# A change to a kernel

A Trainium2 kernel in raw Bass. Each change is traced through the code before it is run; then its result is given, and at the end why.

## The inputs

From the reference program:

~~~python
D_MODEL = 1024
BATCH = 1
SEQ = 256
DEPTH = 2
MLA_HEADS = 8
MLA_NOPE = 64
MLA_ROPE = 32
MLA_QK = MLA_NOPE + MLA_ROPE
MLA_V = 64
MLA_Q_RANK = 384
MLA_KV_RANK = 256
ROPE_BASE = 10000.0
Q_BLOCK = 128
GLA_HEADS = 4
GLA_DK = 64
GLA_DV = 128
GLA_GATE_RANK = 16
GLA_TAU = 16.0
GLA_CHUNK = 64
S5_CH = 512
S5_GROUP = 16
S5_GROUPS = S5_CH // S5_GROUP
S5_STATE = 64
S5_DT_MIN = 0.001
S5_DT_MAX = 0.1
N_BRANCH = 3
BRANCH_W = 512
D_FF = 4 * D_MODEL
EPS = 1e-6
IN_SIZES = (MLA_Q_RANK, MLA_KV_RANK, MLA_ROPE,
            GLA_HEADS * GLA_DK, GLA_HEADS * GLA_DK, GLA_HEADS * GLA_DV, GLA_GATE_RANK, GLA_HEADS * GLA_DV,
            S5_CH,
            N_BRANCH * D_MODEL)
D_IN = sum(IN_SIZES)
DEPTH_2 = 1
HEAD_DIM = 64
HEADS_PER_GROUP = 8
DILATED_GROUPS = ((128, 1), (512, 4), (2048, 16))
N_GROUPS = len(DILATED_GROUPS)
N_ATTN_HEADS = N_GROUPS * HEADS_PER_GROUP
ATTN_W = N_ATTN_HEADS * HEAD_DIM
ATTN_OUT_W = HEADS_PER_GROUP * HEAD_DIM
BLOCK = 128
RMS_EPS = 1e-6
def setup_inputs(seed=0):
    out = dict(first_inputs(seed))
    for name, value in second_inputs(seed + 1).items():
        if name != "x":
            out[name + "_2"] = value
    return out
def setup_inputs(seed=0):
    import zlib
    import numpy as np
    out = dict(_drawn_inputs(seed))
    spreads = {}
    factors = {'mla_q_norm_g': 8.0,
     'mla_kv_norm_g': 8.0,
     'mla_q_head_g': 8.0,
     'mla_k_head_g': 8.0,
     'gla_b_gate': 2.752,
     'gla_out_g': 5.876,
     's5_lam_re': 64.0,
     's5_b_re': 3.423,
     's5_b_im': 3.375,
     's5_c_re': 3.444,
     's5_c_im': 3.448,
     's5_b_glu': 48.772,
     'gate_b': 8.0,
     'rel_bias_table_2': 8.005,
     'b_glu_2': 18.075,
     'b_dw_2': 9.731,
     'b_conv_ln_2': 18.719,
     'b_conv_out_2': 12.407,
     'g_post_ffn_2': 8.524,
     'g_pre_mix_2': 6.216,
     'g_conv_ln_2': 6.663,
     'g_post_mix_2': 7.252}
    for name, (base, spread) in spreads.items():
        noise = np.random.default_rng([zlib.crc32(name.encode()), seed]).standard_normal(out[name].shape)
        drawn = base * np.exp(spread * noise) if base else spread * noise
        out[name] = __import__('jax').numpy.asarray(drawn.astype(out[name].dtype))
    for name, factor in factors.items():
        out[name] = (out[name] * factor).astype(out[name].dtype)
    return out
~~~

## The kernel

This version passes the check below. Parts that the changes do not touch are left out, as marked.

~~~python
import numpy as np
P = 128
T = 256
NT = T // P
DM = 1024
KD = DM // P
DEPTH = 2
HEADS, NOPE, ROPE, VD = 8, 64, 32, 64
QK = NOPE + ROPE
QR, KVR = 384, 256
GH, GDK, GDV, GRANK, CHUNK = 4, 64, 128, 16, 64
S5C, S5G, S5I, S5N = 512, 32, 16, 64
# ... lines 13 to 19 left out
C_GK = C_GQ + GH * GDK
C_GV = C_GK + GH * GDK
# ... lines 22 to 84 left out
        self.s, self.per, self.base = s, per, base
    def __call__(self, l, k):
        return self.per * l + k + self.base
def gate_tile(i):
# ... lines 89 to 95 stand in the diff
    s += [("s5_w_glu", 0, 4, 256 * i, 256) for i in range(2)]
    s += [("mla_w_ukv", 0, 2, 512 * i, 512) for i in range(2)]
    s += [("w_br_s5", 0, 4, 256 * i, 256) for i in range(4)]
    s += gates[16:20]
# ... lines 100 to 104 left out
    down = [[("w_ff2", P * (2 * c + i), 1, 0, DM) for i in range(2)] for c in range(FF // 256)]
# ... lines 106 to 109 left out
def build(nc, A, consts_dram, oneh_dram, where, out_dram, scratch):
# ... lines 111 to 118 left out
    NS = len(SLABS)
# ... lines 120 to 124 left out
    U_Z, U_GV, U_GATE, U_GG, U_UQ, U_GLU, U_QS, U_UKV, U_KS, U_GATE0, U_FF = 0, 10, 12, 20, 21, 25, 27, 31, 37, 41, 45
    def gate_use(u):
        return U_GATE + u if u < 8 else U_GATE0 + u - 8
    NU = U_FF + NCH
    PG_BANKS = 3
    ctx = ExitStack()
    with ctx:
        def sb(name, shape, dt=f32, c=ctx):
            return c.enter_context(nc.sbuf_tensor(name, shape, dt))
        def sem(name):
            return ctx.enter_context(nc.semaphore(name))
# ... lines 136 to 138 left out
        h_hi = sb("h_hi", [P, KD, T], f32r)
        h_lo = sb("h_lo", [P, KD, T], f32r)
        sq = sb("sq", [P, KD, T])
# ... lines 142 to 145 left out
        rs = sb("rs", [P, 2 * T])
# ... lines 147 to 197 left out
        ps = ctx.enter_context(nc.psum_tensor("ps", [P, 8 * 512], f32))
        def bank(i):
            return ps[:, 512 * i:512 * i + 512]
        def pair(i):
            return bank(i).rearrange("p (a t) -> p a t", a=2)
        PG = [bank(i) for i in range(PG_BANKS)]
        PY = bank(3)
        PA = [bank(4 + i) for i in range(4)]
        PAall = ps[:, 2048:4096]
# ... lines 207 to 209 left out
        used = sig("used", NS, 1)
        evac = sig("evac", NU, 1)
# ... lines 212 to 224 left out
        hf_ok = sig("hf_ok", 3)
        hh_ok = sig("hh_ok", 3)
        hl_ok = sig("hl_ok", 3)
# ... lines 228 to 283 left out
        x_end = sig("x_end", 1, 1)
# ... lines 285 to 291 left out
            return cols[p0:p1, at:at + 1]
        def slab_w(i, part):
            w, r0, kt, c0, n = SLABS[i]
            return part[i % RING][:, 0:kt * n].rearrange("p (k n) -> p k n", k=kt)
# ... lines 296 to 303 stand in the diff
        k2 = sb("k2", [P, 12, T], c=second)
        v2 = sb("v2", [P, NT, ATTN_W], c=second)
        BB = sb("BB", [P, 24, 2 * P], c=second)
        Up = sb("Up", [P, KD, CONVW - 1 + T], c=second)
        CA = sb("CA", [P, KD, T], c=second)
        G2 = sb("G2", [P, 2 * KD, T], c=second)
        o2_hi = sb("o2_hi", [P, 4, T], f32r, c=second)
        o2_lo = sb("o2_lo", [P, 4, T], f32r, c=second)
        Sb = [sb(f"Sb{i}", [P, 768], c=second) for i in range(2)]
        PT2 = [sb(f"PT2{i}", [P, 768], c=second) for i in range(2)]
        wc = sb("wc", [P, KD, CONVW], c=second)
        nb2 = sb("nb2", [P, 16], c=second)
        st2 = sb("st2", [P, 64], c=second)
# ... lines 317 to 335 left out
        mx2_ok = sig("mx2_ok", 0)
        p2_ex = sig("p2_ex", 0)
        p2_ok = sig("p2_ok", 0)
        pt2_ps = sig("pt2_ps", 0)
        pt2_ok = sig("pt2_ok", 0)
        pv2_ps = sig("pv2_ps", 0)
        o2h_ok = sig("o2h_ok", 0)
        o2l_ok = sig("o2l_ok", 0)
        conv_ok = sig("conv_ok", 0)
        mu_ps = sig("mu_ps", 0)
        mu_ok = sig("mu_ok", 0)
        xc_ok = sig("xc_ok", 0)
        lsq_ok = sig("lsq_ok", 0)
        ln_ps = sig("ln_ps", 0)
        ln_rs = sig("ln_rs", 0)
        lnf_ok = sig("lnf_ok", 0)
        lnb_ok = sig("lnb_ok", 0)
        ao_ok = sig("ao_ok", 0)
        co_ok = sig("co_ok", 0)
# ... lines 355 to 364 left out
        def col2(name, i=0):
            at = ROWS2[name][0] + i
            return cols[:, at:at + 1]
# ... lines 368 to 376 left out
        S_AT, PT_AT = 2048, 3072
        def o2_ps(pr):
            return reverse(PY[:, 0:T].rearrange("p (n c) -> p n c", c=P))
        def sp_second(sp):
            for i in range(N2):
# ... lines 382 to 389 left out
                if i == 2:
                    sp.wait_ge(x_end.s, x_end(L, 0))
                    sp.dma_start(oneh, oneh_dram[:, 0:384]).then_inc(tab_in.s, 16)
                    sp.dma_start(tabl, oneh_dram[:, 384:408]).then_inc(tab_in.s, 16)
                    sp.wait_ge(tab_in.s, 32)
# ... lines 395 to 397 left out
                    sp.dma_start(wdw, A["w_dw_2"][0]).then_inc(tab_in.s, 16)
                if i == 10:
                    sp.wait_ge(brow_ok.s, 1)
                    sp.dma_start(scratch, brow).then_inc(brow_out.s, 16)
                    sp.wait_ge(brow_out.s, 16)
                    band = bass.AP(scratch.tensor, 0, [[1, P], [384, 24], [1, 2 * P]])
                    sp.dma_start(BB[:, :, :], band).then_inc(bb_in.s, 16)
            sp.wait_ge(fin_ok.s, 1)
            sp.dma_start(out_dram[0].rearrange("(b p) n -> p b n", p=P), out_v).then_inc(stored.s, 16)
            sp.wait_ge(stored.s, 16)
        def pool_second(pool):
            for i in range(N2):
                _, _, kt, _, n = SL2[i]
                pool.wait_ge(hi_done.s, hi_done(L, i + 1))
                pool.wait_ge(used.s, used(L, max(i - RING + 1, 0)))
                nc.gpsimd.tensor_tensor(out=w_lo[i % RING][:, 0:kt * n], in0=raw[i % RING][:, 0:kt * n],
                                        in1=w_hi[i % RING][:, 0:kt * n], op=ALU.subtract).then_inc(lo_done.s, 1)
        def act_second(act):
# ... lines 416 to 418 left out
            def link(ins):
                step[0] += 1
                ins.then_inc(step2_a.s, 1)
                act.wait_ge(step2_a.s, step[0])
            def prep(upto):
                while ready[0] < min(upto, N2):
                    i = ready[0]
                    _, _, kt, _, n = SL2[i]
                    act.wait_ge(loaded[i % RING].s, loaded[i % RING](L, 16 * (i // RING + 1)))
                    act.wait_ge(used.s, used(L, max(i - RING + 1, 0)))
                    A_(w_hi[i % RING][:, 0:kt * n], raw[i % RING][:, 0:kt * n], ACT.Copy).then_inc(hi_done.s, 1)
                    ready[0] += 1
            def evacuate(u, last, writes):
                prep(last + RING)
                act.wait_ge(used.s, used(L, last + 1))
                for n, (o, i, f, kw) in enumerate(writes):
                    ins = A_(o, i, f, **kw)
                    if n == len(writes) - 1:
                        ins.then_inc(evac.s, 1)
            def rms(src, n, dst, eps="eps"):
                act.preload_act_table_set("natural_log_exp_and_others")
                link(A_(dst, src, ACT.Ln, scale=1.0 / n, bias=C(eps)))
                return A_(dst, dst, ACT.Exp, scale=-0.5)
            def pre_norm(k, slab):
                A_(sq[:, :, :], xT[:, :, :], ACT.Square).then_inc(sq_ok.s, 1)
                prep(slab)
                act.wait_ge(ss_ok.s, ss_ok(L, k))
                rms(PA[0][:, 0:T], DM, rs[:, 0:T]).then_inc(rs_ok.s, 1)
                act.wait_ge(hf_ok.s, hf_ok(L, 1 if k == 1 else 4))
                A_(h_hi[:, :, :], sq[:, :, :], ACT.Copy).then_inc(hh_ok.s, 1)
            def post_norm(k):
                A_(sq[:, :, :], PAall.rearrange("p (a t) -> p a t", t=T), ACT.Square).then_inc(post_sq.s, 1)
                act.wait_ge(post_ss.s, k)
                rms(PY[:, 0:T], DM, rs[:, 0:T]).then_inc(post_rs.s, 1)
            act.wait_ge(x_end.s, x_end(L, 0))
            pre_norm(1, 2)
            act.wait_ge(cols2_ok.s, 1)
            for j in range(KD):
# ... lines 457 to 459 left out
                evacuate(V_GLU + j, J_GLU + 2 * j + 1, [
                    (fr[:, j % 2, 0, :], b[:, 0, :], ACT.Identity, dict(bias=col2("b_glu", j))),
                    (fr[:, j % 2, 1, :], b[:, 1, :], ACT.Tanh, dict(scale=0.5, bias=nb2[:, j:j + 1]))])
            act.wait_ge(cols2_ok.s, 2)
            for r, (V0, J0, dst) in enumerate(((V_Q, J_Q, q2), (V_K, J_K, k2))):
                for u in range(6):
                    src = PG[(V0 + u) % 3].rearrange("p (n c) -> p n c", c=P)
                    d = dst[:, 2 * u:2 * u + 2, :].rearrange("p a t -> p (a t)").rearrange("p (n c) -> p n c", c=P)
                    evacuate(V0 + u, J0 + 2 * u + 1, [(d, src if r else reverse(src), ACT.Copy, {})])
# ... lines 469 to 498 stand in the diff
            A_(sq[:, :, :], CA[:, :, :], ACT.Square).then_inc(lsq_ok.s, 1)
            act.wait_ge(ln_ps.s, 1)
            rms(PY[:, 0:T], DM, rs[:, 0:T], "eps_ln").then_inc(ln_rs.s, 1)
            prep(J_CO + 2)
            act.wait_ge(lnf_ok.s, 1)
            for j in range(KD):
                A_(sq[:, j, :], CA[:, j, :], ACT.Tanh, scale=0.5, bias=nb2[:, 8 + j:9 + j])
            for j in range(KD):
                ins = A_(CA[:, j, :], CA[:, j, :], ACT.Identity, bias=col2("b_conv_ln", j))
# ... lines 508 to 513 stand in the diff
            prep(J_FF + 2)
            act.wait_ge(used.s, used(L, J_MO + KD))
            post_norm(1)
            act.wait_ge(post_ok.s, 1)
            pre_norm(2, J_FF + 2)
            for c in range(NC2):
                if c >= 2:
                    act.wait_ge(ff2_ok.s, c - 1)
                u = V_FF + 2 * c
# ... lines 523 to 529 left out
            act.wait_ge(used.s, used(L, N2))
            post_norm(2)
        def dve_second(dve):
            V = nc.vector
            step = [0]
            def link(ins):
                step[0] += 1
                ins.then_inc(step2_d.s, 1)
                dve.wait_ge(step2_d.s, step[0])
            def tt(out, a, b, op):
                return V.tensor_tensor(out=out, in0=a, in1=b, op=op)
            def stt(out, a, s, b, op0, op1):
                return V.scalar_tensor_tensor(out=out, in0=a, scalar=s, in1=b, op0=op0, op1=op1)
            def pre_norm(k, gain):
                dve.wait_ge(rs_ok.s, rs_ok(L, k))
                for j in range(KD):
                    ins = stt(sq[:, j, :], xT[:, j, :], col2(gain, j), rs[:, 0:T], ALU.mult, ALU.mult)
                ins.then_inc(hf_ok.s, 1)
                f = 1 if k == 1 else 4
                dve.wait_ge(hh_ok.s, hh_ok(L, f))
                tt(h_lo[:, :, :], sq[:, :, :], h_hi[:, :, :], ALU.subtract).then_inc(hl_ok.s, 1)
                dve.wait_ge(hl_ok.s, hl_ok(L, f))
# ... lines 552 to 563 left out
            V.tensor_scalar(nb2[:, 8:16], cols[:, a:a + 8], 0.5, None, ALU.mult).then_inc(cols2_ok.s, 1)
# ... lines 565 to 572 left out
            for j in range(KD):
                dve.wait_ge(evac.s, evac(L, V_GLU + j + 1))
                stt(Up[:, j, CONVW - 1:], fr[:, j % 2, 1, :], 1.0, fr[:, j % 2, 0, :], ALU.add, ALU.mult)\
                    .then_inc(glu_ok.s, 1)
            dve.wait_ge(glu_ok.s, KD)
            for j in range(KD):
                link(V.tensor_scalar(CA[:, j, :], Up[:, j, 0:T], wc[:, j, 0:1], None, ALU.mult))
            for k in range(1, CONVW):
                for j in range(KD):
                    ins = stt(CA[:, j, :], Up[:, j, k:k + T], wc[:, j, k:k + 1], CA[:, j, :], ALU.mult, ALU.add)
                link(ins)
# ... lines 584 to 589 stand in the diff
                h = n // 2
                dve.wait_ge(s2_ps.s, n + 1)
                S3 = ps[:, S_AT:S_AT + 3 * w].rearrange("p (g k) -> p g k", g=3)
                bias = BB[:, :, :].rearrange("p (g h) k -> p h g k", g=3)[:, h, :, 2 * P - w:2 * P]
                dst = Sb[b][:, 0:3 * w].rearrange("p (g k) -> p g k", g=3)
                stt(dst, S3, 0.125, bias, ALU.mult, ALU.add).then_inc(s2_rd.s, 1)
                dve.wait_ge(s2_rd.s, n + 1)
                link(V.tensor_reduce(st2[:, b:b + 1], Sb[b][:, 0:3 * w], AX.X, ALU.max))
                V.tensor_scalar(st2[:, 2 + n:3 + n], st2[:, b:b + 1], -1.0, None, ALU.mult).then_inc(mx2_ok.s, 1)
            def normalise(n):
                w = 3 * P * (n % 2 + 1)
                dve.wait_ge(p2_ex.s, n + 1)
                link(V.reciprocal(st2[:, 40 + n:41 + n], st2[:, 20 + n:21 + n]))
                V.tensor_scalar(Sb[n % 2][:, 0:w], Sb[n % 2][:, 0:w], st2[:, 40 + n:41 + n], None, ALU.mult)\
                    .then_inc(p2_ok.s, 1)
            def pair_lo(pr):
                dve.wait_ge(o2h_ok.s, pr + 1)
                o3 = [x[:, pr, :].rearrange("p (n c) -> p n c", c=P) for x in (o2_lo, o2_hi)]
                tt(o3[0], o2_ps(pr), o3[1], ALU.subtract).then_inc(o2l_ok.s, 1)
# ... lines 609 to 645 stand in the diff
            dve.wait_ge(hl_ok.s, hl_ok(L, 3))
            post_norm(1, "g_post_mix")
            pre_norm(2, "g_pre_ffn")
            for c in range(NC2):
                th, gt, up_ = ffb[c % 2]
                dve.wait_ge(evac.s, evac(L, V_FF + 2 * c + 2))
                if c >= 2:
                    dve.wait_ge(used.s, used(L, down2_at(c - 2) + 2))
                link(stt(gt, th, 1.0, gt, ALU.add, ALU.mult))
                link(tt(gt, gt, up_, ALU.mult))
                link(V.tensor_scalar(f_hi[c % 2][:, :, :], gt, 0.5, None, ALU.mult))
                stt(f_lo[c % 2][:, :, :], gt, 0.5, f_hi[c % 2][:, :, :], ALU.mult, ALU.subtract).then_inc(ff2_ok.s, 1)
            post_norm(2, "g_post_ffn")
            dve.wait_ge(fin_ps.s, 1)
            V.tensor_copy(sq[:, :, :].rearrange("p a t -> p (a t)"), PAall).then_inc(fin_ok.s, 1)
        def pe_second(pe):
            MM = nc.tensor.matmul
            ones = C("ones")
            def split_mm(out, w, x, first_k, last_k, skip=False):
                MM(out, w[0], x[0], start=first_k, stop=False, skip_group_check=skip)
                MM(out, w[0], x[1], start=False, stop=False, skip_group_check=skip)
                return MM(out, w[1], x[0], start=False, stop=last_k, skip_group_check=skip)
            def weights(i):
                pe.wait_ge(lo_done.s, lo_done(L, i + 1))
                return slab2(i, w_hi), slab2(i, w_lo)
            def free(u):
                pe.wait_ge(evac.s, evac(L, max(u - PG_BANKS + 1, 0)))
            def product(i, out, c0, x_hi, x_lo):
                wh, wl = weights(i)
                kt = SL2[i][2]
                for k in range(kt):
# ... lines 677 to 682 stand in the diff
                return last
            def tiles(J0, V0, lo, hi):
                for t in range(lo, hi):
                    u = V0 + t // 2
                    if t % 2 == 0:
                        free(u)
                    product(J0 + t, pair(u % 3)[:, t % 2, :], 0, h_hi, h_lo).then_inc(used.s, 1)
            pe.wait_ge(x_end.s, x_end(L, 0))
# ... lines 691 to 693 left out
            pe.wait_ge(sq_ok.s, sq_ok(L, 1))
            sums(sq, KD, PA[0][:, 0:T]).then_inc(ss_ok.s, 1)
            pe.wait_ge(hl_ok.s, hl_ok(L, 1))
# ... lines 697 to 703 left out
            tiles(J_GLU, V_GLU, 4, 16)
            tiles(J_Q, V_Q, 0, 12)
            tiles(J_K, V_K, 0, 12)
            for t in range(12):
                u = V_V + t // 2
# ... lines 709 to 721 stand in the diff
                rr_ = slice(64 * (h % 2), 64 * (h % 2) + 64)
                if n:
                    pe.wait_ge(s2_rd.s, n)
                for g in range(3):
                    t = (8 * g + h) // 2
                    at = S_AT + w * g
# ... lines 728 to 733 stand in the diff
                h, b = n // 2, n % 2
                w = P * (b + 1)
                if n + 1 < 16:
                    scores(n + 1)
                pe.wait_ge(p2_ok.s, n + 1)
                if n:
                    pe.wait_ge(pt2_ok.s, n)
                for i in range(3 * (b + 1)):
# ... lines 742 to 748 stand in the diff
                m = 3 * (b + 1)
                for i in range(m):
                    g, kb = i // (b + 1), i % (b + 1)
                    c = HD2 * (8 * g + h)
                    last = MM(PY[64 * (h % 2):64 * (h % 2) + 64, P * b:P * b + P], v2[:, kb, c:c + HD2],
                              PT2[b][:, P * i:P * i + P], start=i == 0, stop=i == m - 1)
                if n % 4 == 3:
                    last.then_inc(pv2_ps.s, 1)
            pe.wait_ge(o2l_ok.s, 4)
            for s in range(4):
# ... lines 759 to 772 stand in the diff
            pe.wait_ge(post_sq.s, 1)
            sums(sq, KD, PY[:, 0:T]).then_inc(post_ss.s, 1)
            pe.wait_ge(sq_ok.s, sq_ok(L, 2))
            sums(sq, KD, PA[0][:, 0:T]).then_inc(ss_ok.s, 1)
            pe.wait_ge(hl_ok.s, hl_ok(L, 4))
            def up(c):
                for s in range(2):
                    u = V_FF + 2 * c + s
                    free(u)
                    for m in range(2):
                        product(up2_at(c) + 2 * s + m, pair(u % 3)[:, m, :], 0, h_hi, h_lo).then_inc(used.s, 1)
            up(0)
            for c in range(NC2):
# ... lines 786 to 788 left out
                if c == 0:
                    pe.wait_ge(rs_ok.s, rs_ok(L, 2))
                for k in range(2):
                    wh, wl = weights(down2_at(c) + k)
# ... lines 793 to 797 left out
                    last.then_inc(used.s, 1)
            pe.wait_ge(post_sq.s, 2)
            sums(sq, KD, PY[:, 0:T]).then_inc(post_ss.s, 1)
# ... lines 801 to 806 left out
        def y_take(dve, l, g, stt):
            dve.wait_ge(y_ps.s, y_ps(l, g + 1))
            stt(sq[:, g, :], Z[:, Z_SU + g, :], col("s5_d", g), PY[:, 0:T], ALU.mult, ALU.add)\
# ... lines 810 to 812 left out
        def _(sp):
            sp.wait_ge(rows_zero.s, 1)
            sp.dma_start(cst[:, :], consts_dram).then_inc(consts_in.s, 16)
            xv = sq[:, :, :].rearrange("p a t -> p (a t)").rearrange("p (b n) -> p b n", b=NT)
# ... lines 817 to 822 stand in the diff
                        if name.startswith("s5_lam"):
                            src = src.rearrange("o (j g) n -> (o j) (g n)", g=2)
                        elif name == "s5_d":
# ... lines 826 to 830 left out
                        sp.dma_start(rows[at:at + n, 0:src.shape[1]], src).then_inc(vec_in.s, 16)
                    sp.dma_start(dtr[:, 0:2], A["s5_log_dt"][one].rearrange("o (j g) -> (o j) g", g=2))\
                      .then_inc(vec_in.s, 16)
                    sp.dma_start(wg, A["gla_w_gate"][one].rearrange("o r n -> (o r) n")).then_inc(vec_in.s, 16)
                def load(i):
                    w, r0, kt, c0, n = SLABS[i]
# ... lines 837 to 843 stand in the diff
                                mat = A[name][one].rearrange("o (j g) n i -> (o g) n j i", g=2)[g]
                                sp.dma_start(Bn[64 * g:64 * g + 64, r, :, :], mat).then_inc(mat_in.s, 16)
                        for r, name in enumerate(("s5_c_re", "s5_c_im")):
                            mat = A[name][one].rearrange("o (q g) i n -> (o g i) q n", q=4)
                            sp.dma_start(Cn[:, r, :, :], mat).then_inc(mat_in.s, 16)
                    sp.dma_start(slab_w(i, raw), src).then_inc(loaded[i % RING].s, 16)
# ... lines 850 to 853 left out
            sp_second(sp)
        @block.gpsimd
        def _(pool):
            with pool.Fori(0, DEPTH) as l:
                for i in range(NS):
                    _, _, kt, _, n = SLABS[i]
                    pool.wait_ge(hi_done.s, hi_done(l, i + 1))
                    pool.wait_ge(used.s, used(l, max(i - RING + 1, 0)))
# ... lines 862 to 866 left out
        def _(act):
            step = [0]
            def link(ins, l):
                step[0] += 1
                ins.then_inc(act_step.s, 1)
                act.wait_ge(act_step.s, act_step(l, step[0]))
# ... lines 873 to 875 left out
            with act.Fori(0, DEPTH) as l:
                step[0] = 0
                ready = [0]
                def prep(upto):
                    while ready[0] < min(upto, NS):
                        i = ready[0]
                        _, _, kt, _, n = SLABS[i]
                        act.wait_ge(loaded[i % RING].s, loaded[i % RING](l, 16 * (i // RING + 1)))
                        act.wait_ge(used.s, used(l, max(i - RING + 1, 0)))
                        A_(w_hi[i % RING][:, 0:kt * n], raw[i % RING][:, 0:kt * n], ACT.Copy)\
                            .then_inc(hi_done.s, 1)
                        ready[0] += 1
                def evacuate(u, last, writes):
                    prep(last + RING)
                    act.wait_ge(used.s, used(l, last + 1))
                    for n, (o, i, f, kw) in enumerate(writes):
                        ins = A_(o, i, f, **kw)
                        if n == len(writes) - 1:
                            ins.then_inc(evac.s, 1)
                def rms(src_ps, n, dst, p1=P):
                    link(A_(dst, src_ps, ACT.Ln, scale=1.0 / n, bias=C("eps", 0, p1)), l)
                    return A_(dst, dst, ACT.Exp, scale=-0.5)
                def norm_part(k, slab):
                    A_(sq[:, :, :], xT[:, :, :], ACT.Square).then_inc(sq_ok.s, 1)
                    prep(slab)
                    act.wait_ge(ss_ok.s, ss_ok(l, k + 1))
                    rms(PA[0][:, 0:T], DM, rs[:, 0:T]).then_inc(rs_ok.s, 1)
                act.wait_ge(xt_ok.s, 1)
                act.wait_ge(x_end.s, x_end(l, 0))
                act.wait_ge(vec_in.s, vec_in(l, vec_in.per))
                A_(dtr[:, 0:2], dtr[:, 0:2], ACT.Exp).then_inc(dt_row.s, 1)
                norm_part(0, 2)
                act.wait_ge(hf_ok.s, hf_ok(l, 1))
                A_(h_hi[:, :, :], sq[:, :, :], ACT.Copy).then_inc(hh_ok.s, 1)
                for u in range(10):
# ... lines 911 to 917 left out
                    if u == 4:
                        act.wait_ge(evac.s, evac(l, 5))
                        act.wait_ge(hl_ok.s, hl_ok(l, 1))
                        A_(sq[:, 0:5, :], Z[:, Z_CQ:Z_CQ + 5, :], ACT.Square).then_inc(lat_sq.s, 1)
# ... lines 922 to 943 left out
                def gate(u):
                    b = pair(gate_use(u) % 3)
                    evacuate(gate_use(u), gate_slab(2 * u + 1), [
                        (G[:, gate_tile(2 * u + i), :], b[:, i, :], ACT.Identity,
                         dict(bias=col("gate_b", gate_tile(2 * u + i)))) for i in range(2)])
# ... lines 949 to 1036 left out
                def exps(n):
                    pr, b = n // 2, n % 2
                    act.wait_ge(mx_ok.s, mx_ok(l, n + 1))
                    w = P * (b + 1)
                    for hh in range(2):
                        ins = A_(Pb[n % 2][:, hh * w:hh * w + w], PA[n % 2][:, hh * w:hh * w + w], ACT.Exp,
                                 bias=st[:, 8 + 2 * n + hh:9 + 2 * n + hh], scale=QK ** -0.5,
                                 accum_out=st[:, 24 + 2 * n + hh:25 + 2 * n + hh])
                    ins.then_inc(p_ex.s, 1)
                def take_pair(pr):
                    act.wait_ge(pv_ps.s, pv_ps(l, pr + 1))
                    A_(o_hi[:, pr, :], PY[:, 0:T], ACT.Copy).then_inc(oh_pair.s, 1)
# ... lines 1049 to 1087 left out
        def _(dve):
# ... lines 1089 to 1091 left out
            def link(ins):
                step[0] += 1
                ins.then_inc(dve_step.s, 1)
                dve.wait_ge(dve_step.s, dve_step(lay[0], step[0]))
            def tt(out, a, b, op):
                return V.tensor_tensor(out=out, in0=a, in1=b, op=op)
            def stt(out, a, s, b, op0, op1):
                return V.scalar_tensor_tensor(out=out, in0=a, scalar=s, in1=b, op0=op0, op1=op1)
# ... lines 1100 to 1116 left out
            with dve.Fori(0, DEPTH) as l:
# ... lines 1118 to 1356 left out
                def normalise(n):
                    w = P * (n % 2 + 1)
                    dve.wait_ge(p_ex.s, p_ex(l, n + 1))
                    link(V.reciprocal(st[:, 40 + 2 * (n % 2):42 + 2 * (n % 2)], st[:, 24 + 2 * n:26 + 2 * n]))
                    for hh in range(2):
                        v = Pb[n % 2][:, hh * w:hh * w + w]
                        c = 40 + 2 * (n % 2) + hh
                        ins = V.tensor_scalar(v, v, st[:, c:c + 1], None, ALU.mult)
                    ins.then_inc(p_ok.s, 1)
                def pair_lo(pr):
                    dve.wait_ge(oh_pair.s, oh_pair(l, pr + 1))
                    split_lo(o_lo[:, pr, :], PY[:, 0:T], o_hi[:, pr, :]).then_inc(ol_pair.s, 1)
# ... lines 1369 to 1378 left out
                dve.wait_ge(hh_ok.s, hh_ok(l, 2))
                stt(h_lo[:, :, :], G[:, 0:KD, :], 0.5, h_hi[:, :, :], ALU.mult, ALU.subtract).then_inc(hl_ok.s, 1)
                dve.wait_ge(used.s, used(l, I_OUT + KD))
# ... lines 1382 to 1385 left out
                for c in range(NCH):
                    f = fr[:, c % 2, :, :]
                    dve.wait_ge(evac.s, evac(l, U_FF + c + 1))
                    if c >= 2:
                        dve.wait_ge(used.s, used(l, down_at(c - 2) + 2))
# ... lines 1391 to 1393 left out
                dve.wait_ge(used.s, used(l, NS))
                tt(xT[:, :, :], xT[:, :, :], PAall.rearrange("p (a t) -> p a t", t=T), ALU.add)\
                    .then_inc(x_end.s, 1)
                dve.wait_ge(x_end.s, x_end(l, 1))
# ... lines 1398 to 1400 left out
        def _(pe):
            MM = nc.tensor.matmul
            def split_mm(out, w, x, first_k, last_k, skip=False):
                a = MM(out, w[0], x[0], start=first_k, stop=False, skip_group_check=skip)
                MM(out, w[0], x[1], start=False, stop=False, skip_group_check=skip)
                return MM(out, w[1], x[0], start=False, stop=last_k, skip_group_check=skip)
# ... lines 1407 to 1409 left out
            def free(l, u):
                pe.wait_ge(evac.s, evac(l, max(u - PG_BANKS + 1, 0)))
            def product(l, i, out, c0, n, x_hi, x_lo, x0=0, kt=None):
                wh, wl = slab_w(i, w_hi), slab_w(i, w_lo)
                kt = kt or SLABS[i][2]
                for k in range(kt):
# ... lines 1416 to 1421 stand in the diff
            for j in range(KD):
                for b in range(NT):
                    last = nc.tensor.transpose(PAall[:, T * j + P * b:T * j + P * b + P],
                                               xv[:, b, P * j:P * j + P], C("ident"))
            last.then_inc(xt_ps.s, 1)
            with pe.Fori(0, DEPTH) as l:
                ones = C("ones")
                def sums(x, n, out, p1=P):
                    for j in range(n):
                        last = MM(out, ones[0:p1, 0:p1], x[:, j, :], start=j == 0, stop=j == n - 1)
                    return last
                def gates(lo, hi):
                    for i in range(lo, hi):
# ... lines 1435 to 1438 left out
                        product(l, gate_slab(i), pair(u % 3)[:, i % 2, :], 0, P, h_hi, h_lo).then_inc(used.s, 1)
# ... lines 1440 to 1446 left out
                sums(sq, KD, PA[0][:, 0:T]).then_inc(ss_ok.s, 1)
                pe.wait_ge(hl_ok.s, hl_ok(l, 1))
                for t, (c0, n) in enumerate(Z_COLS):
# ... lines 1450 to 1453 left out
                    out = pair((U_Z + t // 2) % 3)[0:n, t % 2, :]
                    product(l, i, out, 0, n, h_hi, h_lo).then_inc(used.s, 1)
                    if t == 11:
                        pe.wait_ge(lat_sq.s, lat_sq(l, 1))
                        sums(sq, 3, PA[0][:, 0:T])
                        sums(sq[:, 3:5, :], 2, PA[0][:, T:2 * T]).then_inc(lat_ss.s, 1)
                for t in range(4):
                    i = I_GV + t
# ... lines 1462 to 1473 stand in the diff
                        i = first_slab + s
                        weights(l, i)
                        for m in range(2):
                            last = product(l, i, pair(4 + s)[:, m, :], P * m, P, x_hi, x_lo)
                        last.then_inc(used.s, 1)
# ... lines 1479 to 1527 left out
                for s in range(4):
# ... lines 1529 to 1533 left out
                    last.then_inc(used.s, 1)
                pe.wait_ge(ol_ok.s, ol_ok(l, 2))
                for s in range(2):
# ... lines 1537 to 1541 left out
                    last.then_inc(used.s, 1)
                head_sums(qsq, U_QS)
                for s in range(2):
                    i = I_UKV + s
                    wh, wl = weights(l, i)
# ... lines 1547 to 1553 left out
                    for b in range(NT):
                        tb = slice(P * b, P * b + P)
# ... lines 1556 to 1621 left out
                def scores(n):
                    pr, b = n // 2, n % 2
# ... lines 1624 to 1634 left out
                for n in range(8):
                    pr, b = n // 2, n % 2
# ... lines 1637 to 1651 left out
                    if b == 0 and n:
                        pe.wait_ge(ol_pair.s, ol_pair(l, pr))
# ... lines 1654 to 1663 left out
                pe.wait_ge(hl_ok.s, hl_ok(l, 2))
                for m in range(KD):
                    i = I_OUT + m
                    weights(l, i)
                    last = product(l, i, PAall[:, T * m:T * m + T], 0, P, h_hi, h_lo).then_inc(used.s, 1)
                pe.wait_ge(sq_ok.s, sq_ok(l, 2))
                sums(sq, KD, PA[0][:, 0:T]).then_inc(ss_ok.s, 1)
                pe.wait_ge(hl_ok.s, hl_ok(l, 3))
                def up(c):
                    for m in range(2):
# ... lines 1674 to 1677 left out
                        product(l, i, pair((U_FF + c) % 3)[:, m, :], 0, P, h_hi, h_lo).then_inc(used.s, 1)
                up(0)
                for c in range(NCH):
# ... lines 1681 to 1685 left out
                    for k in range(2):
                        i = down_at(c) + k
                        wh, wl = weights(l, i)
# ... lines 1689 to 1693 left out
                        last.then_inc(used.s, 1)
# ... lines 1695 to 1697 left out
HD2, ATTN_W, CONVW, FFN2 = 64, 1536, 31, 2816
# ... lines 1699 to 1719 left out
        a[33 * g + np.where(ok, bucket, 32), np.arange(383)] = 1.0
        a[33 * g + 32, 384 + 8 * g:384 + 8 * g + 8] = -1e30
    return a
def second_slabs():
# ... lines 1724 to 1733 stand in the diff
    down = [[("w_ffn_out", P * (2 * c + i), 1, 0, DM) for i in range(2)] for c in range(FFN2 // 256)]
    s += up[0]
    for c in range(len(up)):
        s += (up[c + 1] if c + 1 < len(up) else []) + down[c]
# ... lines 1738 to 1741 left out
_INS = ['x', 'norm1_g', 'w_in', 'mla_q_norm_g', 'mla_w_uq', 'mla_kv_norm_g', 'mla_w_ukv', 'mla_q_head_g',
# ... lines 1743 to 1766 left out
~~~

## The check

Each version is built for the chip and then run in the instruction-level simulator with its race detector on. The run must end, and the outputs must be finite and agree with the reference within bounds. A version can fail by a data race, a semaphore race, a deadlock, NaN or inf, wrong values, a read of memory that it has not written, or a refusal by the build. The simulator fills memory that was never written with NaN and refuses most reads of bytes that still belong to an earlier tile.

## Change 1, to the kernel above

~~~diff
--- before.py
+++ after.py
@@ -89,7 +89,7 @@
     return KD * (2 - i // KD) + i % KD
 def first_slabs():
     s = [("w_in", 0, KD, c, n) for c, n in Z_COLS]
-    s += [("w_in", 0, KD, C_GV + P * i, P) for i in range(4)]
+    s += [("w_in", 4 * P * (i % 2), 4, C_GV + 256 * (i // 2), 256) for i in range(4)]
     gates = [("w_in", 0, KD, C_GATE + P * gate_tile(i), P) for i in range(24)]
     s += gates[:16]
     s += [("mla_w_uq", 0, 3, 2 * QK * i, 2 * QK) for i in range(4)]
@@ -296,8 +296,8 @@
         SL2 = second_slabs()
         N2 = len(SL2)
         L = DEPTH
-        J_GLU, J_Q, J_K, J_V, J_GATE, J_AO, J_CO, J_MO, J_FF = 0, 16, 28, 40, 52, 68, 72, 80, 88
-        V_GLU, V_Q, V_K, V_V, V_GATE, V_FF = 0, 8, 14, 20, 26, 34
+        J_GLU, J_Q, J_K, J_V, J_GATE, J_CO, J_AO, J_MO, J_FF = 0, 16, 28, 40, 52, 68, 76, 80, 88
+        V_GLU, V_Q, V_K, V_V, V_GATE, V_CO, V_FF = 0, 8, 14, 20, 26, 34, 38
         NC2 = FFN2 // 256
         second = ExitStack()
         q2 = sb("q2", [P, 12, T], c=second)
@@ -469,30 +469,9 @@
             for u in range(6):
                 evacuate(V_V + u, J_V + 2 * u + 1,
                          [(v2[:, :, 256 * u:256 * u + 256], pair((V_V + u) % 3), ACT.Copy, {})])
-            def gate(u):
+            for u in range(8):
                 evacuate(V_GATE + u, J_GATE + 2 * u + 1,
                          [(G2[:, 2 * u:2 * u + 2, :], pair((V_GATE + u) % 3), ACT.Tanh, dict(scale=0.5))])
-            def exps(n):
-                w = 3 * P * (n % 2 + 1)
-                act.wait_ge(mx2_ok.s, n + 1)
-                A_(Sb[n % 2][:, 0:w], Sb[n % 2][:, 0:w], ACT.Exp, bias=st2[:, 2 + n:3 + n],
-                   accum_out=st2[:, 20 + n:21 + n]).then_inc(p2_ex.s, 1)
-            def take_pair(pr):
-                act.wait_ge(pv2_ps.s, pr + 1)
-                A_(o2_hi[:, pr, :].rearrange("p (n c) -> p n c", c=P), o2_ps(pr), ACT.Copy).then_inc(o2h_ok.s, 1)
-            exps(0)
-            for n in range(16):
-                w = 3 * P * (n % 2 + 1)
-                if n + 1 < 16:
-                    exps(n + 1)
-                if n % 4 == 0 and n:
-                    take_pair(n // 4 - 1)
-                act.wait_ge(pt2_ps.s, n + 1)
-                A_(PT2[n % 2][:, 0:w], ps[:, PT_AT:PT_AT + w], ACT.Copy).then_inc(pt2_ok.s, 1)
-                if n % 2 == 1:
-                    gate(n // 2)
-            take_pair(3)
-            prep(J_AO + 4)
             act.wait_ge(mu_ps.s, 1)
             A_(rs[:, T:2 * T], PY[:, 0:T], ACT.Copy, scale=1.0 / DM).then_inc(mu_ok.s, 1)
             act.wait_ge(xc_ok.s, 1)
@@ -508,6 +487,31 @@
             ins.then_inc(lnb_ok.s, 1)
             act.wait_ge(hf_ok.s, hf_ok(L, 2))
             A_(h_hi[:, :, :], CA[:, :, :], ACT.Copy, scale=0.5).then_inc(hh_ok.s, 1)
+            def exps(n):
+                w = 3 * P * (n % 2 + 1)
+                act.wait_ge(mx2_ok.s, n + 1)
+                A_(Sb[n % 2][:, 0:w], Sb[n % 2][:, 0:w], ACT.Exp, bias=st2[:, 2 + n:3 + n],
+                   accum_out=st2[:, 20 + n:21 + n]).then_inc(p2_ex.s, 1)
+            def take_pair(pr):
+                act.wait_ge(pv2_ps.s, pr + 1)
+                A_(o2_hi[:, pr, :].rearrange("p (n c) -> p n c", c=P), o2_ps(pr), ACT.Copy).then_inc(o2h_ok.s, 1)
+            exps(0)
+            for n in range(16):
+                w = 3 * P * (n % 2 + 1)
+                if n % 4 == 0 and n:
+                    take_pair(n // 4 - 1)
+                act.wait_ge(pt2_ps.s, n + 1)
+                A_(PT2[n % 2][:, 0:w], ps[:, PT_AT:PT_AT + w], ACT.Copy).then_inc(pt2_ok.s, 1)
+                if n + 1 < 16:
+                    exps(n + 1)
+                if n % 4 == 3:
+                    u = n // 4
+                    b = pair((V_CO + u) % 3)
+                    evacuate(V_CO + u, J_CO + 2 * u + 1, [
+                        (CA[:, 2 * u + i, :], b[:, i, :], ACT.Identity, dict(bias=col2("b_conv_out", 2 * u + i)))
+                        for i in range(2)])
+            take_pair(3)
+            prep(J_AO + 4 + 2)
             prep(J_MO + 2)
             act.wait_ge(hf_ok.s, hf_ok(L, 3))
             A_(h_hi[:, :, :], G2[:, 0:KD, :], ACT.Copy, scale=0.5).then_inc(hh_ok.s, 1)
@@ -584,6 +588,18 @@
             for j in range(KD):
                 ins = V.tensor_scalar(CA[:, j, :], CA[:, j, :], 0.5, col2("b_dw", j), ALU.mult, ALU.add)
             ins.then_inc(conv_ok.s, 1)
+            dve.wait_ge(mu_ok.s, 1)
+            tt(CA[:, :, :], CA[:, :, :], rs[:, T:2 * T].unsqueeze(1).to_broadcast([P, KD, T]), ALU.subtract)\
+                .then_inc(xc_ok.s, 1)
+            dve.wait_ge(xc_ok.s, 1)
+            dve.wait_ge(ln_rs.s, 1)
+            for j in range(KD):
+                ins = stt(CA[:, j, :], CA[:, j, :], col2("g_conv_ln", j), rs[:, 0:T], ALU.mult, ALU.mult)
+            ins.then_inc(lnf_ok.s, 1)
+            dve.wait_ge(lnb_ok.s, 1)
+            stt(CA[:, :, :], sq[:, :, :], 1.0, CA[:, :, :], ALU.add, ALU.mult).then_inc(hf_ok.s, 1)
+            dve.wait_ge(hh_ok.s, hh_ok(L, 2))
+            stt(h_lo[:, :, :], CA[:, :, :], 0.5, h_hi[:, :, :], ALU.mult, ALU.subtract).then_inc(hl_ok.s, 1)
             def maxima(n):
                 b = n % 2
                 w = P * (b + 1)
@@ -609,37 +625,21 @@
             dve.wait_ge(bb_in.s, 16)
             maxima(0)
             for n in range(16):
+                normalise(n)
                 if n + 1 < 16:
                     if n >= 1:
                         dve.wait_ge(pt2_ps.s, n)
                     maxima(n + 1)
-                normalise(n)
                 if n % 4 == 0 and n:
                     pair_lo(n // 4 - 1)
             pair_lo(3)
-            dve.wait_ge(mu_ok.s, 1)
-            tt(CA[:, :, :], CA[:, :, :], rs[:, T:2 * T].unsqueeze(1).to_broadcast([P, KD, T]), ALU.subtract)\
-                .then_inc(xc_ok.s, 1)
-            dve.wait_ge(xc_ok.s, 1)
-            dve.wait_ge(ln_rs.s, 1)
-            for j in range(KD):
-                ins = stt(CA[:, j, :], CA[:, j, :], col2("g_conv_ln", j), rs[:, 0:T], ALU.mult, ALU.mult)
-            ins.then_inc(lnf_ok.s, 1)
-            dve.wait_ge(lnb_ok.s, 1)
-            stt(CA[:, :, :], sq[:, :, :], 1.0, CA[:, :, :], ALU.add, ALU.mult).then_inc(hf_ok.s, 1)
-            dve.wait_ge(hh_ok.s, hh_ok(L, 2))
-            stt(h_lo[:, :, :], CA[:, :, :], 0.5, h_hi[:, :, :], ALU.mult, ALU.subtract).then_inc(hl_ok.s, 1)
+            g, gc = G2[:, 0:KD, :], G2[:, KD:2 * KD, :]
+            dve.wait_ge(evac.s, evac(L, V_CO + 4))
+            stt(gc, gc, 1.0, CA[:, :, :], ALU.add, ALU.mult).then_inc(co_ok.s, 1)
+            dve.wait_ge(co_ok.s, 1)
             dve.wait_ge(used.s, used(L, J_AO + 4))
-            g, gc = G2[:, 0:KD, :], G2[:, KD:2 * KD, :]
             stt(g, g, 1.0, PAall.rearrange("p (a t) -> p a t", t=T), ALU.add, ALU.mult).then_inc(ao_ok.s, 1)
             dve.wait_ge(ao_ok.s, 1)
-            link(V.tensor_scalar(gc, gc, 1.0, None, ALU.add))
-            dve.wait_ge(used.s, used(L, J_CO + KD))
-            for j in range(KD):
-                ins = stt(G2[:, KD + j, :], PAall[:, T * j:T * j + T], col2("b_conv_out", j), G2[:, KD + j, :],
-                          ALU.add, ALU.mult)
-            ins.then_inc(co_ok.s, 1)
-            dve.wait_ge(co_ok.s, 1)
             tt(g, g, gc, ALU.add).then_inc(hf_ok.s, 1)
             dve.wait_ge(hh_ok.s, hh_ok(L, 3))
             stt(h_lo[:, :, :], g, 0.5, h_hi[:, :, :], ALU.mult, ALU.subtract).then_inc(hl_ok.s, 1)
@@ -677,6 +677,14 @@
                     last = split_mm(out, (wh[:, k, c0:c0 + P], wl[:, k, c0:c0 + P]),
                                     (x_hi[:, k, :], x_lo[:, k, :]), k == 0, k == kt - 1)
                 return last
+            def token_major(out, wh, wl, half):
+                for b in range(NT):
+                    tb = slice(P * b, P * b + P)
+                    for k in range(4):
+                        last = split_mm(out[:, b, :], (h_hi[:, 4 * half + k, tb], h_lo[:, 4 * half + k, tb]),
+                                        (wh[:, k, :], wl[:, k, :]), half == 0 and k == 0 and b == 0,
+                                        half == 1 and k == 3, skip=True)
+                return last
             def sums(x, n, out):
                 for j in range(n):
                     last = MM(out, ones, x[:, j, :], start=j == 0, stop=j == n - 1)
@@ -709,13 +717,7 @@
                 wh, wl = weights(J_V + t)
                 if t % 2 == 0:
                     free(u)
-                for b in range(NT):
-                    out = pair(u % 3)[:, b, P * (t % 2):P * (t % 2) + P]
-                    tb = slice(P * b, P * b + P)
-                    for k in range(KD):
-                        last = split_mm(out, (h_hi[:, k, tb], h_lo[:, k, tb]), (wh[:, k, :], wl[:, k, :]),
-                                        k == 0, k == KD - 1)
-                last.then_inc(used.s, 1)
+                token_major(pair(u % 3), wh, wl, t % 2).then_inc(used.s, 1)
             def scores(n):
                 h, b = n // 2, n % 2
                 w = P * (b + 1)
@@ -728,6 +730,13 @@
                     last = MM(ps[:, at:at + w], q2[rr_, t, P * b:P * b + P], k2[rr_, t, 0:w],
                               start=True, stop=True)
                 last.then_inc(s2_ps.s, 1)
+            tiles(J_GATE, V_GATE, 0, 12)
+            pe.wait_ge(conv_ok.s, 1)
+            sums(CA, KD, PY[:, 0:T]).then_inc(mu_ps.s, 1)
+            tiles(J_GATE, V_GATE, 12, 14)
+            pe.wait_ge(lsq_ok.s, 1)
+            sums(sq, KD, PY[:, 0:T]).then_inc(ln_ps.s, 1)
+            tiles(J_GATE, V_GATE, 14, 16)
             pe.wait_ge(evac.s, evac(L, V_V + 6))
             scores(0)
             for n in range(16):
@@ -742,7 +751,10 @@
                     last = nc.tensor.transpose(ps[:, PT_AT + P * i:PT_AT + P * i + P], Sb[b][:, P * i:P * i + P],
                                                C("ident"))
                 last.then_inc(pt2_ps.s, 1)
-                tiles(J_GATE, V_GATE, n, n + 1)
+                if n % 2:
+                    if n == 1:
+                        pe.wait_ge(hl_ok.s, hl_ok(L, 2))
+                    tiles(J_CO, V_CO, n // 2, n // 2 + 1)
                 pe.wait_ge(pt2_ok.s, n + 1)
                 if n % 4 == 0 and n:
                     pe.wait_ge(o2l_ok.s, n // 4)
@@ -759,14 +771,7 @@
                 for m in range(2):
                     last = product(J_AO + s, pair(4 + s)[:, m, :], P * m, o2_hi, o2_lo)
                 last.then_inc(used.s, 1)
-            pe.wait_ge(conv_ok.s, 1)
-            sums(CA, KD, PY[:, 0:T]).then_inc(mu_ps.s, 1)
-            pe.wait_ge(lsq_ok.s, 1)
-            sums(sq, KD, PY[:, 0:T]).then_inc(ln_ps.s, 1)
-            pe.wait_ge(hl_ok.s, hl_ok(L, 2))
             pe.wait_ge(ao_ok.s, 1)
-            for m in range(KD):
-                product(J_CO + m, PAall[:, T * m:T * m + T], 0, h_hi, h_lo).then_inc(used.s, 1)
             pe.wait_ge(hl_ok.s, hl_ok(L, 3))
             for m in range(KD):
                 product(J_MO + m, PAall[:, T * m:T * m + T], 0, h_hi, h_lo).then_inc(used.s, 1)
@@ -817,6 +822,7 @@
             sp.dma_start(xv, A["x"][0].rearrange("(b p) n -> p b n", p=P)).then_inc(x_in.s, 16)
             with sp.Fori(0, DEPTH) as l:
                 one = bass.ds(l, 1)
+                layer_ready = x_end(l, 0)
                 def vectors():
                     for name, (at, n) in ROWS.items():
                         src = A[name][one]
@@ -837,7 +843,7 @@
                     src = A[w][one, r0:r0 + kt * P, c0:c0 + n].rearrange("o (k p) n -> (o p) k n", p=P)
                     sp.wait_ge(lo_done.s, lo_done(l, max(i - RING + 1, 0)))
                     if i == 3:
-                        sp.wait_ge(x_end.s, x_end(l, 0))
+                        sp.wait_ge(x_end.s, layer_ready)
                     if i == 4:
                         for r, name in enumerate(("s5_b_re", "s5_b_im")):
                             for g in range(2):
@@ -1416,6 +1422,14 @@
                     last = split_mm(out, (wh[:, k, c0:c0 + n], wl[:, k, c0:c0 + n]),
                                     (x_hi[:, x0 + k, :], x_lo[:, x0 + k, :]), k == 0, k == kt - 1)
                 return last
+            def token_major(out, wh, wl, half):
+                for b in range(NT):
+                    tb = slice(P * b, P * b + P)
+                    for k in range(4):
+                        last = split_mm(out[:, b, :], (h_hi[:, 4 * half + k, tb], h_lo[:, 4 * half + k, tb]),
+                                        (wh[:, k, :], wl[:, k, :]), half == 0 and k == 0 and b == 0,
+                                        half == 1 and k == 3, skip=True)
+                return last
             pe.wait_ge(consts_in.s, 16)
             pe.wait_ge(x_in.s, 16)
             xv = sq[:, :, :].rearrange("p a t -> p (a t)").rearrange("p (b n) -> p b n", b=NT)
@@ -1462,12 +1476,7 @@
                     wh, wl = weights(l, i)
                     if t % 2 == 0:
                         free(l, U_GV + t // 2)
-                    for b in range(NT):
-                        out = pair((U_GV + t // 2) % 3)[:, b, P * (t % 2):P * (t % 2) + P]
-                        tb = slice(P * b, P * b + P)
-                        for k in range(KD):
-                            last = split_mm(out, (h_hi[:, k, tb], h_lo[:, k, tb]), (wh[:, k, :], wl[:, k, :]),
-                                            k == 0, k == KD - 1)
+                    last = token_major(pair((U_GV + t // 2) % 3), wh, wl, t % 2)
                     last.then_inc(used.s, 1)
                 def branch(first_slab, x_hi, x_lo):
                     for s in range(4):
@@ -1724,10 +1733,11 @@
     s = []
     for j in range(KD):
         s += [("w_in", 0, KD, 3 * ATTN_W + P * j, P), ("w_in", 0, KD, 3 * ATTN_W + DM + P * j, P)]
-    s += [("w_in", 0, KD, P * i, P) for i in range(36)]
+    s += [("w_in", 0, KD, P * i, P) for i in range(24)]
+    s += [("w_in", 4 * P * (i % 2), 4, 2 * ATTN_W + 256 * (i // 2), 256) for i in range(12)]
     s += [("w_in", 0, KD, 3 * ATTN_W + 2 * DM + P * i, P) for i in range(16)]
+    s += [("w_conv_out", 0, KD, P * i, P) for i in range(KD)]
     s += [("w_attn_out", 0, 4, 256 * i, 256) for i in range(4)]
-    s += [("w_conv_out", 0, KD, P * i, P) for i in range(KD)]
     s += [("w_mix_out", 0, KD, P * i, P) for i in range(KD)]
     up = [[("w_ffn_in", 0, KD, FFN2 * g + P * (2 * c + i), P) for g in range(2) for i in range(2)]
           for c in range(FFN2 // 256)]
~~~

### Trace

1. Hunks in order:
   - `first_slabs`: the four GV slabs become 4 k-tiles x 256 columns, in two row halves.
   - Constants: J_CO=68, J_AO=76 (swapped), new V_CO=34, V_FF=38.
   - ACT: all eight gate evacuations (G2) run in a loop before the LayerNorm steps. Attention `exps`/`take_pair` (Sb, PT2, st2, banks 3-7) follow them, with conv-out evacuations into CA.
   - DVE: the LayerNorm block (CA, rs, h_lo; mu_ok, xc_ok, lnf_ok, hf_ok, hl_ok) moves ahead of attention. `normalise(n)` precedes `maxima(n + 1)`. The tail combine takes CA instead of PSUM.
   - PE second stage: `token_major` for V. The gate tiles and both LayerNorm sums (PY) precede `scores(0)`. Conv-out tiles sit in the attention loop. The old sums and conv-out products are removed.
   - SP: `layer_ready` is hoisted.
   - PE first stage: a second `token_major`, used for GV.
   - `second_slabs`: V slabs in halves, conv-out before attn-out.

2. GV slabs. i=0..3 give rows 0, 512, 0, 512 and columns C_GV+0, +0, +256, +256. Each part holds 4*256=1024 elements, as 8*128 did. The pair h_hi[4*half+k] with wh[k] covers k-tiles 0-3, then 4-7. That is the full contraction, and the weight slot size is unchanged.

3. `token_major` accumulation. Does a single start over two 256-column regions lose sums? For half=0, b=0, k=0, start is set. The Trainium skill's PSUM page says this clears the bits of the whole 2 KiB bank on the written quadrants, here all four. The b=1 first matmul has start False, finds clear bits and overwrites. Half 1 never starts, so it adds to both regions. In `split_mm` only the first matmul of three gets `first_k`, so no second clear follows. 256 fp32 columns stay in one bank. `free` runs at t even, before the only start. Closed by `half == 0 and k == 0 and b == 0`.

4. Slab list and indices. 16 GLU, 24 Q/K (16..39), 12 V (40..51), 16 gate (52..67), 8 conv-out (68..75), 4 attn-out (76..79), mix at 80. These match the J constants. Uses: V 20..25, gate 26..33, CO 34..37, FF from 38. The evac count stays dense.

5. `layer_ready = x_end(l, 0)` is the same expression of l, taken inside the same `Fori` body. The wait value is unchanged.

6. New PE order before attention:
   - `tiles(J_GATE, V_GATE, 0, 12)`
   - wait conv_ok, `sums(CA, ...)` into PY, inc mu_ps
   - `tiles(J_GATE, V_GATE, 12, 14)`
   - `pe.wait_ge(lsq_ok.s, lsq_ok(L, 1))`, sums of sq into PY, inc ln_ps
   - `tiles(J_GATE, V_GATE, 14, 16)`

   Tile t consumes slab 52+t and increments used once. The first group brings the slab count to 64 and the second to 66. The third would bring it to 68.

7. ACT side of the same stretch. `for u in range(8): evacuate(V_GATE + u, J_GATE + 2 * u + 1, ...)`, where `evacuate` does `prep(last + RING)` and then `act.wait_ge(used.s, used(L, last + 1))`.
   - u=0: last=53, needs 54 slabs used; the first PE group supplies it.
   - u=5: last=63, needs 64; supplied by the first group.
   - u=6: last=65, needs 66; supplied by tiles 12 and 13, once PE is past conv_ok.
   - u=7: last=67, needs 68; this requires tiles 14 and 15.

   Only after this loop come `act.wait_ge(mu_ps.s, 1)`, the copy to rs with mu_ok, the xc_ok wait, and `A_(sq, CA, ACT.Square).then_inc(lsq_ok.s, 1)`.

8. Can PE issue tiles 14 and 15 without that Square? They stand after PE's lsq_ok wait in its single stream. The target: `sig("lsq_ok", 0)` has per=0, and the similarly declared mu_ps, xc_ok and ln_ps are waited at plain 1, so the wait needs one increment. The printed increment of lsq_ok is the ACT Square alone. So PE waits for lsq_ok, lsq_ok waits for ACT to pass the evacuation at u=7, and that waits for used to count slabs 66 and 67, which PE issues only after lsq_ok.

9. Could anything loosen this cycle? The used base is common to every wait, so an offset cannot supply two missing slabs. The `prep` inside u=7 can only add a wait. RING's value is in a left-out line and does not alter the final used wait. DVE cannot help: it finishes conv_ok, then stops at mu_ok, which ACT gives after the loop. Before the change the gates were interleaved with attention on both engines, and the LayerNorm sums came after all sixteen tiles, so the cycle was absent. The cycle is closed on every schedule.

10. Does PE reach the lsq_ok wait without an earlier failure? conv_ok comes from DVE's convolution, whose inputs are the GLU evacuations and weights. ACT does those evacuations before Q, K and V, so this part moves on. The mu sum writes PY (bank 3) while gate uses go to banks 0-2, with free(u) waiting for the evacuation three uses back. The ACT read of PY waits for mu_ps. The second PY write would wait for lsq_ok, later than the ACT read of the first. No same-bank overlap appears there.

11. Attention order, briefly.
    - First trip: DVE `maxima(0)`, `normalise(0)` after p2_ex 1, then `maxima(1)`. ACT `exps(0)`, PT2 copy after pt2_ps 1, then `exps(1)` after mx2_ok 2. PE issues `scores(1)` before waiting p2_ok 1, so no circle.
    - n=4: `maxima(5)` writes Sb[1] and waits pt2_ps 4, so transpose 3 is finished. ACT `take_pair(0)` waits pv2_ps 1, given by PE at n=3.
    - n=15: no further scores; `take_pair(3)` waits pv2_ps 4.

    This order holds by itself.

12. Conv-out in that loop. Tile 0 at n=1 and tile 1 at n=3, then ACT evacuates u=0 at n=3 after pt2_ps 4. PE issues tile 1 before its wait on pt2_ok 4, so the used wait of 70 can be met. At n=15 tile 7 gives 76. CA is overwritten only after tile consumption, which follows hl_ok(L, 2), by which time DVE has read CA for h_lo. The tail waits evac(L, V_CO + 4) before reading CA. No second fault is found here.

13. Weighing: slab geometry, PSUM accumulation and attention order close. The cycle in steps 7 and 8 is certain and comes before attention. ACT is expected to stop at `evacuate(V_GATE + 7, 67)`, PE at `lsq_ok` and DVE at `mu_ok`, so the forecast is a deadlock.

Verdict before the run: it deadlocks (chance of passing: 2 in 100).

### Result

The version deadlocked.

~~~text
DeadlockException: Deadlock detected!
simulate(): machine quiescent with 50 timeline(s) still parked — deadlock:
  core 0 I-13016: parked on SemWait { wait: SyncWait { sync_type: semaphore, id: 204, ant_name: Some("lsq_ok"), wait_mode: sem_ge_imm, wait_value: Some(1), wait_reg: None }, receive_overhead_ns: 29 }
  core 0 I-1370: parked on SemWait { wait: SyncWait { sync_type: semaphore, id: 104, ant_name: Some("lo_done"), wait_mode: sem_ge_imm, wait_value: Some(349), wait_reg: None }, receive_overhead_ns: 0 }
  core 0 I-2450: parked on SemWait { wait: SyncWait { sync_type: semaphore, id: 103, ant_name: Some("hi_done"), wait_mode: sem_ge_imm, wait_value: Some(348), wait_reg: None }, receive_overhead_ns: 8 }
[cut]
~~~

## Trying a fix

Steps 7 and 8 found this: the wait `lsq_ok` at 1 is PE's, id 204. The `lo_done` 349 and `hi_done` 348 waits follow in SP and Pool; the rest is cut. ACT must issue its Square before gate 7, which keeps PE's filler tiles where the change put them.

~~~diff
--- before.py
+++ after.py
@@ -470,11 +470,14 @@
                 evacuate(V_V + u, J_V + 2 * u + 1,
                          [(v2[:, :, 256 * u:256 * u + 256], pair((V_V + u) % 3), ACT.Copy, {})])
-            for u in range(8):
+            def gate(u):
                 evacuate(V_GATE + u, J_GATE + 2 * u + 1,
                          [(G2[:, 2 * u:2 * u + 2, :], pair((V_GATE + u) % 3), ACT.Tanh, dict(scale=0.5))])
+            for u in range(7):
+                gate(u)
             act.wait_ge(mu_ps.s, 1)
             A_(rs[:, T:2 * T], PY[:, 0:T], ACT.Copy, scale=1.0 / DM).then_inc(mu_ok.s, 1)
             act.wait_ge(xc_ok.s, 1)
             A_(sq[:, :, :], CA[:, :, :], ACT.Square).then_inc(lsq_ok.s, 1)
+            gate(7)
             act.wait_ge(ln_ps.s, 1)
             rms(PY[:, 0:T], DM, rs[:, 0:T], "eps_ln").then_inc(ln_rs.s, 1)
~~~

Gate 6 needs only tiles 12 and 13, so ACT reaches the Square and releases PE, whose tiles 14 and 15 then release `gate(7)`. That call still precedes the new write of `h_hi`, so the old values are read first. The order of evacuations stays the same. Tiles 14 and 15 need slabs 66 and 67 prepared by gate 6, which likely holds for this ring. A fault in the new attention order could still be hidden. Chance of passing: 85 in 100.

The patched version passed the check.

The pass confirms that the patch cures the fault in the simulator; it was not run on a chip. It keeps PE's new order and takes order away on ACT, but still leaves more there than the fault requires: the mean copy waits for gate 6, and `rms` waits for `gate(7)`, so tiles 14 and 15 cannot overlap it. Gate 6 could follow the Square, and gate 7 the `rms`. The try says that slabs 66 and 67 need to be prepared by gate 6, which is too strict. `RING` is left out, but the `prep` inside `gate(7)`, which now follows the Square, can prepare them too: for slab 67 or an earlier one it asks for at most used 67, which tile 14 supplies.

## Why change 1 failed

The deciding rule comes from the code: when each of two engines has the other's increment behind its own wait, no schedule releases either. Before change 1 both engines dealt with all the gates during attention, ahead of the LayerNorm handshake, so none of PE's gate tiles stood behind a LayerNorm wait. A chip would hang too, since the Trainium skill's page on debugging hangs lists unsatisfiable semaphore waits as a cause. That is not run.

The trace in hindsight. The forecast was right, by the right cause. Steps 7 and 8 decided it, and the message and the passing run bear them out.

Step 6 misquotes the wait as "pe.wait_ge(lsq_ok.s, lsq_ok(L, 1))"; the code has `pe.wait_ge(lsq_ok.s, 1)`. The value is still 1.

Step 13 rightly places ACT's stop in the `evacuate` call for u=7. Within it, the `prep` inside that call already asks for used 67, one more than the 66 available, so ACT stops before the final used wait. DVE's stop at `mu_ok` is not in the printed part of the message.

The patched version supports the closed doubts on slab geometry, accumulation and attention order, in the simulator only.

To carry over. When per-tile work is moved across a handshake on one engine, list both engines' waits and increments in stream order, and compare the count released before the handshake with the count the other engine needs, its prefetch waits included.
